# A change to a kernel

A Trainium2 kernel in Tile. Each change is traced through the code before it is run; then its result is given, and at the end why.

## The inputs

From the reference program:

~~~python
D_MODEL = 1024
BATCH = 1
SEQ = 512
DEPTH = 1
N_META = 16
D_SSD = D_MODEL
D_CONF = D_MODEL
D_MIX = D_SSD + D_CONF
SSD_HEADDIM = 64
SSD_HEADS = D_SSD // SSD_HEADDIM
SSD_GROUPS = 4
SSD_HPG = SSD_HEADS // SSD_GROUPS
SSD_STATE = 128
SSD_CONV = 4
SSD_CHUNK = 128
D_XBC = D_SSD + 2 * SSD_GROUPS * SSD_STATE
CONF_KERNEL = 31
D_IN = D_SSD + D_XBC + SSD_HEADS + 2 * D_CONF
PEER_HEADS = 8
PEER_NKEYS = 128
PEER_EXPERTS = PEER_NKEYS * PEER_NKEYS
PEER_DKEY = 256
PEER_TOPK = 16
PEER_BLOCK = 256
EPS = 1e-5
HEAD_DIM = 64
N_Q_HEADS = 8
N_KV_HEADS = 2
Q_REP = N_Q_HEADS // N_KV_HEADS
ATTN_WIDTH = N_Q_HEADS * HEAD_DIM
KV_WIDTH = N_KV_HEADS * HEAD_DIM
WINDOW = 128
ATTN_BLOCK = 128
N_GMLP_GROUPS = 8
GMLP_WIDTH = D_MODEL - ATTN_WIDTH
GMLP_GROUP_DIM = GMLP_WIDTH // N_GMLP_GROUPS
CHUNK = 128
MIX_WIDTH = ATTN_WIDTH + GMLP_WIDTH
IN_WIDTH = ATTN_WIDTH + 2 * KV_WIDTH + 2 * GMLP_WIDTH
N_EXPERTS = 32
TOP_K = 4
D_FF = D_MODEL
SWIGLU_LIMIT = 7.0
SWIGLU_ALPHA = 1.702
def setup_inputs(seed=0):
    out = dict(first_inputs(seed))
    for name, value in second_inputs(seed + 1).items():
        if name != "x":
            out[name + "_2"] = value
    return out
def setup_inputs(seed=0):
    import zlib
    import numpy as np
    out = dict(_drawn_inputs(seed))
    spreads = {}
    factors = {'ssd_conv_b': 2.778,
     'ssd_D': 10.657,
     'conf_conv_b': 3.146,
     'conf_ln_g': 2.779,
     'conf_ln_b': 5.152,
     'b_in_2': 3.62,
     'sinks_2': 49.815,
     'ln_v_g_2': 6.527,
     'ln_v_b_2': 24.121,
     'b_spatial_2': 4.153,
     'b_router_2': 4.347,
     'b_gate_2': 8.0,
     'b_up_2': 8.0,
     'b_down_2': 6.364,
     'ln2_b_2': 2.852,
     'ssd_norm_w': 2.751,
     'norm_ffn_w': 2.884,
     'b_out_2': 2.699}
    for name, (base, spread) in spreads.items():
        noise = np.random.default_rng([zlib.crc32(name.encode()), seed]).standard_normal(out[name].shape)
        drawn = base * np.exp(spread * noise) if base else spread * noise
        out[name] = __import__('jax').numpy.asarray(drawn.astype(out[name].dtype))
    for name, factor in factors.items():
        out[name] = (out[name] * factor).astype(out[name].dtype)
    return out
~~~

## The kernel

This version passes the check below. Parts that the changes do not touch are left out, as marked.

~~~python
from contextlib import ExitStack
import numpy as np
import concourse.bass as bass
import concourse.tile as tile
from concourse import mybir
F32 = mybir.dt.float32
F32R = mybir.dt.float32r
BF = mybir.dt.bfloat16
I32 = mybir.dt.int32
U32 = mybir.dt.uint32
AF = mybir.ActivationFunctionType
OP = mybir.AluOpType
# ... lines 13 to 30 left out
def layout(i):
# ... lines 32 to 37 left out
    for j in range(8):
        cols.append(np.arange(3088 + 128 * j, 3088 + 128 * (j + 1)))
        cols.append(np.arange(4112 + 128 * j, 4112 + 128 * (j + 1)))
    cols.append(np.arange(2048, 3072))
    cols.append(np.arange(1024, 2048))
# ... lines 43 to 69 left out
    for n in ("gate", "up", "down"):
# ... lines 71 to 83 left out
FUSE, GF = 104, 3.0
# ... lines 85 to 89 left out
class K:
# ... lines 91 to 94 left out
    def pool(self, st, name, bufs=1, space=None, side=None):
# ... lines 96 to 98 left out
        return st.enter_context(self.tc.tile_pool(name=name, bufs=bufs, **kw))
# ... lines 100 to 172 left out
    def phase_a(self):
# ... lines 174 to 177 left out
        mid = self.pool(st, "mid")
        xbc = mid.tile([128, 16, 528], F32, name="xbc")
        zt = mid.tile([128, 4, 1024], F32, name="zt")
        dts = mid.tile([128, 5, 16], F32, name="dts")
        dta = mid.tile([128, 5, 16], F32, name="dta")
        nacs, ea, dd, cd = (mid.tile([128, 5, 16], F32, name=q) for q in ("nacs", "ea", "dd", "cd"))
# ... lines 184 to 209 left out
        def wsplit(i):
            if i < 40:
                HL[i] = self.split(ip, W.pop(i), [128, 1024], "w", bufs=3, lo_eng=nc.gpsimd)
            elif i < 42:
                ks = slice(4 * (i - 40), 4 * (i - 39))
                w = W.pop(i).rearrange("p (k f) -> p k f", k=4)
# ... lines 216 to 277 left out
        def tap():
            while dve:
                g = dve.pop(0)
# ... lines 281 to 293 left out
        def offload(n):
            while n and pool:
                c = next(pool[0], None)
                if c is None:
                    pool.pop(0)
# ... lines 299 to 311 left out
        def chunk(i):
            hi, lo = HL.pop(i)
# ... lines 314 to 319 left out
        def conf(j, pa, pg):
# ... lines 321 to 338 left out
            def on_pool():
# ... lines 340 to 354 left out
                summed.append(j)
                yield 1
            dve.append(on_dve())
            pool.append(on_pool())
# ... lines 359 to 391 left out
        for n in range(2):
            pz = [self.bank("pz") for _ in range(4)]
            for kk in range(4):
# ... lines 395 to 398 left out
                hi, lo = HL.pop(i)
# ... lines 400 to 493 left out
        XT, BT, CB, XD, XW, LL, SS, Y = {}, {}, {}, {}, {}, {}, {}, {}
        def trans(c):
# ... lines 496 to 498 left out
            for q in (2, 0, 1):
                if q == 2 and c == 4:
                    continue
# ... lines 502 to 529 left out
        def state(c):
            n = SP5[c][2]
            Sn = SS[c + 1] = sp.tile([128, 1024], F32, name="S", bufs=2)
            S = SS.get(c)
            for g in range(2):
# ... lines 535 to 540 left out
                if S is None:
                    nc.vector.tensor_copy(Sn[:, gs], p)
                else:
                    nc.gpsimd.tensor_mul(v3(Sn)[:, 8 * g:8 * g + 8], v3(S)[:, 8 * g:8 * g + 8],
                                         bc(cd, c)[:, 8 * g:8 * g + 8])
                    nc.vector.tensor_add(Sn[:, gs], Sn[:, gs], p)
        def ymm(c, g):
            _, o, n = SP5[c]
            L = LL.pop((c, g))
# ... lines 550 to 600 left out
        at = [0]
# ... lines 602 to 608 left out
        def csteps(n):
            while at[0] < min(n, 28):
# ... lines 611 to 621 left out
                w = CF.pop(i)
# ... lines 623 to 868 left out
    def gather_tile(self, xn, t, idx, gate):
        nc, A = self.nc, self.A
        hs = self.h[:, t]
        seq = [("d", 0)]
        for hd in range(8):
            seq += [("d", hd + 1)] if hd < 7 else []
            seq += [("u", hd)]
        items = [(c, hd, k) for c, hd in seq for k in range(16)]
        act, bufs = {}, {}
        issued = 0
        for i, (c, hd, k) in enumerate(items):
# ... lines 880 to 886 left out
            u = bufs.pop(i)
            if c == "d":
                if k == 0:
                    act[hd] = self.a_pool.tile([128, 16], F32, name="act", bufs=4)
                nc.vector.scalar_tensor_tensor(u, u, 1.0, xn, op0=OP.mult, op1=OP.mult, accum_out=act[hd][:, k:k + 1])
# ... lines 892 to 898 left out
    def phase_b(self):
# ... lines 900 to 912 left out
        with ExitStack() as st:
# ... lines 914 to 925 left out
            seq = [A["w_q"][j] for j in range(16)] + [A["w_dT"][b] for b in range(FUSE)]
            ups = [A["w_up"][b * 128:(b + 1) * 128] for b in range(128)]
            for b in range(FUSE, 129):
                seq += [A["w_dT"][b]] if b < 128 else []
                seq += [ups[b - 1]] if b > FUSE else []
            seq += ups[:FUSE]
            at = [0]
            def wload(i):
                if i < len(seq):
                    W[i] = bp.tile([128, 1024], F32, name="wf", bufs=4)
                    nc.sync.dma_start(W[i], seq[i])
            def wsplit(i):
                if i < len(seq):
                    HL[i] = self.split(bp, W.pop(i), [128, 1024], "ws", bufs=3, lo_eng=nc.gpsimd)
            def weights():
# ... lines 941 to 944 left out
                return HL.pop(i)
# ... lines 946 to 952 left out
            with ExitStack() as s2:
# ... lines 954 to 963 left out
                xn = [xn0] + [qx.tile([128, 1024], F32, name="xn", bufs=2) for t in range(2)]
                def tsplit(t, q):
                    ts = slice(t * 128, (t + 1) * 128)
                    self.transpose_split(xh[:, :, ts], xl[:, :, ts], xn[t], (q,))
                def norm(t):
                    nc.vector.scalar_tensor_tensor(xn[t], h[:, t], ss[:, t:t + 1], fw, op0=OP.mult, op1=OP.mult)
# ... lines 970 to 978 left out
                def sumsq(t):
                    sq = xn[t] if t < 3 else qp.tile([128, 1024], F32, name="junk")
# ... lines 981 to 998 left out
                xn.append(qx.tile([128, 1024], F32, name="xn", bufs=2))
# ... lines 1000 to 1007 left out
                def first16(j):
# ... lines 1009 to 1011 left out
                    qT = QT.pop(j)
# ... lines 1013 to 1019 left out
                for j in range(16):
                    hi, lo = weights()
                    p = PQ.pop(j, None)
# ... lines 1023 to 1040 left out
            up = None
            v3 = lambda x: x.rearrange("p (b t) -> p b t", t=16)
            def load_g(j):
                GT[j] = up.tile([128, 24, 128], F32, name="G", bufs=2)
                nc.sync.dma_start(GT[j], self.gmap[:, :, j * 128:j * 128 + 128].rearrange("b p f -> p b f"))
            def load_s(j):
                if j < FUSE // 4:
                    S = up.tile([128, 2, 2, 384], F32, name="S", bufs=3)
                    for q in range(4):
                        ST[4 * j + q] = S[:, q // 2, q % 2]
                    nc.sync.dma_start(S.rearrange("p b c t -> p b (c t)"),
                                      self.smap[2 * j:2 * j + 2].rearrange("b p f -> p b f"))
            def ua(b):
                a = up.tile([128, 384], F32, name="ua", bufs=2)
                j = b % 8
                nc.vector.tensor_mul(v3(a), v3(ST.pop(b)), GT[b // 8][:, :, j * 16:(j + 1) * 16])
                return a
            def act(b):
                AA[b] = self.split(up, ua(b), [128, 384], "ua", bufs=3)
# ... lines 1060 to 1073 left out
            for b in range(FUSE):
# ... lines 1075 to 1079 left out
                if up is None and take(side, 3.3 if b < 12 else SR):
                    sr.close()
                    up = self.pool(sr, "up", side="right")
                if up is not None and FUSE // 8 not in GT and b > FUSE - 8:
# ... lines 1084 to 1119 left out
            junk = lambda: up.tile([128, 24, 128], F32, name="G", bufs=2).rearrange("p a b -> p (a b)")[:, :1024]
            rest = [(b, ua(b)) for b in (FUSE - 2, FUSE - 1)]
            for b, a in rest:
                AA[b] = self.split(up, a, [128, 384], "ua", bufs=3)
# ... lines 1124 to 1154 left out
    def cw_split(self, i, dst=None):
# ... lines 1156 to 1160 left out
        w = self.CW.pop(i)
# ... lines 1162 to 1184 left out
    def split(self, pool, src, shape, tag, bufs=2, hi_eng=None, lo_eng=None):
# ... lines 1186 to 1218 left out
    def phase_c(self):
# ... lines 1220 to 1230 left out
        WO = [tuple(wo[0].tile([128, 8, 512], F32R, name=n) for n in ("c_oh0", "c_ol0"))]
# ... lines 1232 to 1274 left out
        def qk(j):
# ... lines 1276 to 1278 left out
            hi, lo = HL.pop(i)
# ... lines 1280 to 1386 left out
        def attn_b(t):
            mh, ml = mix[t] = tuple(rp.tile([128, 8, 128], F32R, name=n, bufs=2) for n in ("c_mh", "c_ml"))
            sm = SM.pop(t)
# ... lines 1390 to 1401 left out
            def pv(i):
                j0, q = grp[i]
                pT = PT.pop(i)
# ... lines 1405 to 1427 left out
        def sgu_b(t):
            mh, ml = mix[t]
            sq = SG.pop(t)
# ... lines 1431 to 1448 left out
        def ln(t):
            r, s = R.pop(t)
            junk = rp.tile([128, 1024], BF, name="c_junk", bufs=1)
            self.ln_tail(rp, h[:, t], r, s, l1g, l1b, junk)
        def store(t):
# ... lines 1454 to 1475 left out
        WO.append(tuple(op.tile([128, 8, 512], F32R, name=n) for n in ("c_oh1", "c_ol1")))
# ... lines 1477 to 1482 left out
        attn_s(2)
        attn_b(0)
        sgu_b(0)
        attn_e(2)
        load_row(l1g, "l1g")
        load_row(l1b, "l1b")
        for k in range(4):
            wout(1, k)
        outp(0, 0)
        attn_b(1)
        sgu_b(1)
        attn_n(2)
        for k in range(4, 8):
            wout(1, k)
        outp(1, 0)
        attn_s(3)
        attn_e(3)
        outp(0, 1)
        ln(0)
        sgu_a(2)
        attn_n(3)
        attn_b(2)
        outp(1, 1)
        store(0)
        sgu_b(2)
        ln(1)
        RT = [self.route(rp, t) for t in range(4)]
        go = lambda t: next(RT[t], None)
        go(0)
        sgu_a(3)
        store(1)
        outp(2, 0)
        go(0)
        attn_b(3)
        go(1)
        sgu_b(3)
        outp(2, 1)
        go(0)
        ln(2)
        go(1)
        outp(3, 0)
        go(1)
        go(2)
        outp(3, 1)
        go(2)
        s6.close()
        s1.close()
        self.open_weights()
        store(2)
        ln(3)
        go(2)
        go(3)
        store(3)
        self.wsplit()
        go(3)
        self.wsplit()
        go(3)
        st.close()
    def early_x(self, t):
        nc = self.nc
        m = self.em[t]
        nc.vector.tensor_scalar(m, self.io128r, self.rank[:, t, 0:1], self.oh[:, t, 0:1], op0=OP.is_equal, op1=OP.mult)
        if t < 2:
            return
        if t == 2:
            self.px = [self.bank("px0"), self.bank("px1")]
        for q in range(0 if t == 2 else 3, t + 1):
            for k in range(8):
                nc.tensor.matmul(self.px[k // 4][:, k % 4 * 128:k % 4 * 128 + 128], self.h[:, q, k * 128:(k + 1) * 128],
                                 self.em[q], start=(q == 0 and k % 4 == 0), stop=(q == 3 and k % 4 == 3))
    def open_weights(self):
        self.wst = ExitStack()
        self.wfp = self.pool(self.wst, "mwf")
        self.wsp = self.pool(self.wst, "mws")
        self.wring = [self.wfp.tile([128, 2, 1024], F32, name=f"m_wf{i}") for i in range(10)]
        big, small = list(range(2, NBIG)), list(range(NBIG, 32))
        self.order = [0, 1]
        while big or small:
            self.order += [q.pop(0) for q in (small, big) if q]
        n = len(self.order)
# ... lines 1563 to 1569 stand in the diff
        self.wfree, self.wq, self.wahead = list(self.wring), [], 0
        self.wnext()
    def pos_of(self, i):
# ... lines 1573 to 1578 stand in the diff
        t = self.wring.pop(0)
        self.wring.append(t)
        return t
    def wnext(self):
        while self.wseq and self.wfree:
            m, i, q = self.wseq.pop(0)
            w = self.wfree.pop(0)
            src = self.A["e_" + m]
            e = self.pos_of(i)
            if e < D0:
                src = src[e, q].rearrange("k p f -> p k f")
            else:
                if e not in self.perm:
                    self.perm[e] = self.nc.values_load(self.ptab[0:1, e:e + 1], engines=[mybir.EngineType.SP],
                                                       min_val=0, max_val=31)
                src = src[bass.ds(self.perm[e], 1), q].rearrange("o k p f -> p (o k) f")
            self.nc.sync.dma_start(w, src)
            self.wq.append([w, self.is_big(i), q % 2 or m == "gate", None, self.is_wide(i)])
    def wsplit(self):
        nc = self.nc
        e = next((e for e in self.wq if e[1] and e[3] is None), None)
        if e is None or self.wahead == WAHEAD:
            return
        w = e[0]
        wh = self.wsp.tile([128, 2, 1024], F32R, name="m_wh", bufs=WAHEAD)
        wl = self.wsp.tile([128, 2, 1024], F32R, name="m_wl", bufs=WAHEAD)
        for k2 in range(2):
            nc.scalar.copy(wh[:, k2], w[:, k2])
            eng = nc.gpsimd if e[2] and k2 else nc.vector
            eng.tensor_tensor(wl[:, k2], w[:, k2], wh[:, k2], op=OP.subtract)
        e[3] = (wh, wl, w)
        self.wahead += 1
        if not e[4]:
            self.wfree.append(w)
            self.wnext()
    def wtake(self):
        return self.wq.pop(0)
    def wdone(self, e):
        if e[1]:
            self.wahead -= 1
        if not e[1] or e[4]:
            self.wfree.append(e[0])
            self.wnext()
        self.wsplit()
    def route_init(self, st):
        nc = self.nc
        c = self.rtp = self.pool(st, "rtp")
        self.io128r = c.tile([128, 128], F32, name="io128r")
        nc.gpsimd.iota(self.io128r, pattern=[[1, 128]], base=0, channel_multiplier=0,
                       allow_small_or_imprecise_dtypes=True)
        self.negc = c.tile([128, 128], BF, name="negc")
        self.rt = c.tile([128, 8, 32], F32, name="rt")
        nc.sync.dma_start(self.rt, self.A["w_rt"].rearrange("p (k e) -> p k e", e=32))
        self.io32 = c.tile([128, 32], F32, name="io32")
        nc.gpsimd.iota(self.io32, pattern=[[1, 32]], base=0, channel_multiplier=0, allow_small_or_imprecise_dtypes=True)
        self.tok = c.tile([128, 4], I32, name="tok")
        nc.gpsimd.iota(self.tok, pattern=[[128, 4]], base=0, channel_multiplier=1)
        self.oh = c.tile([128, 4, 32], F32, name="oh_e")
        self.gates = c.tile([128, 4, 4], F32, name="gates")
        self.dest = c.tile([128, 4, 4], I32, name="dest")
        self.place = c.tile([128, 4, 4], F32, name="place")
        self.gov = c.tile([128, 4, 4], F32, name="gov")
        self.rank = c.tile([128, 4, 32], F32, name="rank")
        self.ohk = c.tile([128, 4, 4, 32], F32, name="ohk")
        self.rows = c.tile([128, 32], I32, name="rows")
        self.scat, self.man = [], None
        self.io512 = c.tile([128, 32], F32, name="io512")
        nc.gpsimd.iota(self.io512, pattern=[[512, 32]], base=0, channel_multiplier=0, allow_small_or_imprecise_dtypes=True)
        self.em = [c.tile([128, 128], F32, name=f"em{t}") for t in range(4)]
        self.nblk = c.tile([1, 66], I32, name="nblk")
        self.ptab = c.tile([1, 32], I32, name="ptab")
        self.pos = c.tile([128, 32], F32, name="pos")
        self.cnt = c.tile([128, 32], F32, name="cnt")
        self.tokf = c.tile([128, 1], F32, name="tokf")
        nc.vector.tensor_copy(self.tokf, self.tok[:, 0:1])
    def zero_init(self, b):
        nc = self.nc
        if b == 0:
            nc.gpsimd.dma_start(self.rowtab[:16384].rearrange("(p f) o -> p (f o)", p=128), self.zero.bitcast(I32))
            nc.gpsimd.dma_start(self.rowtab[16384:], self.zero[:, :1].bitcast(I32))
    def route(self, cp, t):
        nc = self.nc
        hT = []
        for q in range(2):
            pt = self.bank("pt")
            hT.append(cp.tile([128, 4, 128], F32, name="r_hT", bufs=2))
# ... lines 1665 to 1691 left out
        slot = cp.tile([128, 32], F32, name="r_slot", bufs=2)
# ... lines 1693 to 1701 left out
        for k in range(4):
# ... lines 1703 to 1707 left out
            self.scat.append(i)
# ... lines 1709 to 1757 left out
        scr = mp.tile([128, 1024], F32, name="m_y", bufs=2)
# ... lines 1759 to 1771 left out
        scr2 = mp.tile([128, 1024], F32, name="m_y", bufs=2)
        I = scr2.rearrange("p (e f) -> p e f", f=32)[:1]
# ... lines 1774 to 1779 left out
        nc.vector.tensor_tensor(U, U, I, op=OP.mult)
# ... lines 1781 to 1784 left out
        nc.vector.tensor_reduce(V, I, axis=AX.X, op=OP.add)
# ... lines 1786 to 1842 left out
    def spread_y(self, c, y, stop=True):
        ps = []
        r = y.shape[0]
        for n in range(2):
            ps.append(self.bank("pc"))
# ... lines 1848 to 1896 left out
    def phase_d(self, out):
        nc, A, h, tc = self.nc, self.A, self.h, self.tc
        with ExitStack() as st:
# ... lines 1900 to 1904 left out
            bias = {"gate": bgu[:, :512], "up": bgu[:, 512:], "down": bdn}
# ... lines 1906 to 1911 left out
            S = {}
            N = len(self.order)
            def bload(*ms):
                bf = mp.tile([128, 1024], F32, name="m_y", bufs=2)
# ... lines 1916 to 1930 left out
            def split_x(xg):
                x = xb.pop(0)
# ... lines 1933 to 1938 left out
            def small_x(xg):
                x = xsm.pop(0)
# ... lines 1941 to 1945 left out
            def small_h(hid):
                x = xsm.pop(0)
# ... lines 1948 to 1953 left out
            def free(x):
                (xb if isinstance(x, tuple) else xsm).append(x)
            def fetch(i):
                if i < N:
                    pos = self.order[i]
                    if self.is_big(i):
                        S["xg"] = gather(self.rows[:, pos:pos + 1])
                    else:
                        S["xg"] = gather(self.rows[:64, pos:pos + 1], 64)
            def xnext(i):
                if i < N:
                    S["xn"] = (split_x if self.is_big(i) else small_x)(S["xg"])
                    if self.is_wide(i) or not self.is_big(i):
                        pick(i)
                    if self.is_wide(i):
                        S["xg"] = gather(S["oidx"][:64], 64)
                    else:
                        fetch(i + 1)
            def xwide(i):
                if i < N and self.is_wide(i):
                    S["xw"] = small_x(S["xg"])
# ... lines 1975 to 1989 left out
            def gemm(x, m, i, mid, xw=None):
                pos, big = self.pos_of(i), self.is_big(i)
                ps = [fb.pop(0) for _ in range(2 if big else 1)]
                pw = fb.pop(0) if xw is not None else None
                for q in range(4):
# ... lines 1995 to 2002 left out
                    for f in mid.get(q, ()):
                        f()
                    if (i or m == "down") and m != "gate":
                        next(later, None)
                if big:
                    for n in range(2):
                        r = slice(64 * n, 64 * n + 64)
                        nc.tensor.matmul(ps[n], selr[r, pos:pos + 1].to_broadcast([64, 128]), bias[m][r],
                                         start=False, stop=True)
                else:
                    small_bias(ps[0], m, pos)
                if pw is not None:
                    small_bias(pw, m, pos)
                    return ps, pw
                return ps
            def hidden(pg, pu, big):
                def run():
                    hid = S["hid"] = mp.tile([128, 1024], F32, name="m_hid", bufs=1)
                    for n in range(2 if big else 1):
                        self.act_fn(mp, hid[:, n * 512:(n + 1) * 512], pg[n], pu[n])
                    fb.extend([*pg, *pu])
                return run
            def hid_t(big):
                return lambda: S.__setitem__("ht", (split_x if big else small_h)(S["hid"]))
            def evict(ps, big):
                y = mp.tile([128, 1024], F32, name="m_y", bufs=2)
                for n in range(2):
                    if big:
                        nc.scalar.copy(y[:, n * 512:(n + 1) * 512], ps[n])
                    else:
                        nc.scalar.copy(y[:64, HN[n][1]], ps[0][HN[n][0]])
                fb.extend(ps)
                return y
            def extra():
                at = nc.values_load(self.nblk[0:1, 65:66], engines=[mybir.EngineType.SP], min_val=0, max_val=16256)
                idx = S["oidx"] = mp.tile([128, 1], I32, name="o_idx")
                nc.sync.dma_start(idx, self.rowtab[bass.ds(at, 128)])
            def rest():
                yield from self.dispatch(mp)
                yield
                for t in range(4):
                    nc.gpsimd.tensor_scalar(h[:, t], h[:, t], ALPHA, None, op0=OP.mult)
                    yield
                    yield from self.spread(self.em[t], cm, t)
                    yield
            later = rest()
            for q in (0, 64):
                nc.vector.tensor_add(self.zero[q:q + 64, 32:64], self.ident[q:q + 64, q:q + 32],
                                     self.ident[q:q + 64, q + 32:q + 64])
            nc.vector.memset(sels[0], 0.0)
            nc.vector.memset(blk, 0.0)
            for q in (0, 64):
                nc.vector.memset(blk[q:q + 64, q:q + 64], 1.0)
            nc.vector.memset(sels[1], 0.0)
            x = xb.pop(0)
            for q in range(2):
                p4 = self.px[q].rearrange("p (j f) -> p j f", f=128)
                ks = slice(4 * q, 4 * q + 4)
                nc.scalar.copy(x[0][:, ks], p4)
                nc.vector.tensor_sub(x[1][:, ks], p4, x[0][:, ks])
            banks = [self.bank("pd") for _ in range(8)]
            fb, tb = banks[:6], banks[6:]
            def bank(name):
                tb.append(tb.pop(0))
                return tb[-1]
            self.bank = bank
            cm = self.rt[:, :4].rearrange("p k e -> p (k e)")
            bg = bload("gate", "up")
            pend = []
            def store():
                while pend:
                    dst, y = pend.pop(0)
                    nc.sync.dma_start(dst, y)
            self.rank_experts(mp, selr, *sels)
            ht = None
            for i in range(N):
                big = self.is_big(i)
                if i == 0:
                    mid = {0: [lambda: S.__setitem__("rt", self.load_rows(mp)), extra],
                           2: [lambda: bprep(bgu, bg)],
                           3: [lambda: self.rows_tail(S["rt"], sels[0]), lambda: fetch(1)]}
                elif self.is_wide(i - 1):
                    S["act"]()
# ... lines 2086 to 2091 stand in the diff
                def up(mid):
                    U = gemm(x, "up", i, mid, xw)
                    if wide:
                        S["act"], S["actw"] = hidden(G[0], U[0], True), hidden([G[1]], [U[1]], False)
                        free(xw)
# ... lines 2097 to 2102 stand in the diff
                    before = self.is_big(i - 1)
                    if i == N - 1:
                        mid = {0: [S["act"]], 2: [lambda: S.__setitem__("hn", small_h(S["hid"]))]}
                    else:
                        mid = {1: [lambda: xnext(i + 1)], 3: [lambda: xwide(i + 1)]}
                    ht = S["ht"]
                    pos = self.order[i - 1]
                    if self.is_wide(i - 1):
                        D, Dw = gemm(ht, "down", i - 1, mid, S["hw"])
                        free(S["hw"])
                    else:
                        D = gemm(ht, "down", i - 1, mid)
                    free(ht)
                    S["y"] = evict(D, before)
                    n, r = (128, 128 * pos) if before else (64, 64 * (pos + NBIG))
                    pend.append((self.ybuf[r:r + n], S["y"][:n]))
# ... lines 2119 to 2124 stand in the diff
                    else:
                        mid = {0: [store]}
                    up(mid)
                    x = S["xn"]
            store()
            for t in range(4):
                for k in range(4):
                    if k % 2 == 0:
                        w = self.wfree.pop(0) if self.wfree else self.wsp.tile([128, 2, 1024], F32R, name="m_wh", bufs=WAHEAD).bitcast(F32)
                    yg.append(w[:, k % 2])
                    nc.gpsimd.indirect_dma_start(
                        out=w[:, k % 2], out_offset=None, in_=self.ybuf,
                        in_offset=bass.IndirectOffsetOnAxis(ap=self.dest[:, t, k:k + 1], axis=0))
            l2b = self.row(mp, "l2b", "m_y", bufs=2)
            l2g = self.row(mp, "l2g", "m_hid", bufs=1)
            dg = mp.tile([128, 6, 128], F32, name="m_xg", bufs=1)
            for i, (t, k) in enumerate(PK):
                nc.vector.tensor_scalar(dg[:, i], self.ident, self.gates[:, t, k:k + 1], None, op0=OP.mult)
            D = gemm(S["hn"], "down", N - 1, {})
            y = evict(D, False)[:64]
            tb[:] = [b for b in banks if b not in D] + list(D)
            s = self.rt[:, 4, :8].rearrange("p (t n) -> p t n", n=2)
            O = [self.wfree.pop(0) for _ in range(2)]
            def total(t):
                for k in range(4):
                    if (t, k) in PK:
                        continue
                    nc.vector.scalar_tensor_tensor(h[:, t], yg[4 * t + k], self.gates[:, t, k:k + 1], h[:, t],
                                                   op0=OP.mult, op1=OP.add)
                    yield
                parts = [(dg[:, i], yg[4 * t + k]) for i, (a, k) in enumerate(PK) if a == t]
                yield from self.combine(PC[t], parts, t, s[:, t])
            stat = lambda t: self.last_stat(t, s[:, t], O[t // 2][:, t % 2])
            fin = lambda t: self.last_out(out, t, O[t // 2][:, t % 2], l2g, l2b)
            def both(big, small):
                for i, _ in enumerate(big):
                    for _ in range(6 if i else 1):
                        next(small, None)
                for _ in small:
                    pass
            PC = [self.spread_y(self.em[t], y, t == 0) for t in range(4)]
            both(total(0), iter(()))
            for t in range(1, 4):
                both(total(t), stat(t - 1))
                fin(t - 1)
            self.last_tile(out, 3, s[:, 3], O[1][:, 1], yg[4], l2g, l2b)
            self.man.close()
            self.overflow(mp, xb, gather, mm, s, out)
        self.wst.close()
    def overflow(self, mp, xs, gather, mm, s, out):
        nc, A, tc = self.nc, self.A, self.tc
        ds = bass.ds
        n = nc.values_load(self.nblk[0:1, 0:1], min_val=0, max_val=32)
        with tc.For_i(0, n, 1) as i:
            e = nc.values_load(self.nblk[0:1, ds(i + 1, 1)], min_val=0, max_val=31)
            at = nc.values_load(self.nblk[0:1, ds(i + 33, 1)], min_val=0, max_val=16383)
            idx = mp.tile([128, 1], I32, name="o_idx")
            nc.sync.dma_start(idx, self.rowtab[ds(at, 128)])
            x = xs[0]
            self.transpose_split(*x, gather(idx))
            def biased(m, x):
                b = mp.tile([128, 1024], F32, name="m_y", bufs=2)
                nc.sync.dma_start(b, A["b_" + m][ds(e, 1)].to_broadcast([128, 1024]))
                ps = [self.bank("pm0"), self.bank("pm1")]
                for q in range(4):
                    w = self.wtile()
                    nc.sync.dma_start(w, A["e_" + m][ds(e, 1), q].rearrange("o k p f -> p (o k) f"))
                    wh = self.wsp.tile([128, 2, 1024], F32R, name="m_wh", bufs=WAHEAD)
                    wl = self.wsp.tile([128, 2, 1024], F32R, name="m_wl", bufs=WAHEAD)
                    for k2 in range(2):
                        nc.scalar.copy(wh[:, k2], w[:, k2])
                        nc.vector.tensor_sub(wl[:, k2], w[:, k2], wh[:, k2])
                    mm(ps, x, wh, wl, q, True)
                for n in range(2):
                    ns = slice(n * 512, (n + 1) * 512)
                    nc.vector.tensor_add(b[:, ns], ps[n], b[:, ns])
                return b
            g = biased("gate", x)
            u = biased("up", x)
            hid = mp.tile([128, 1024], F32, name="m_hid", bufs=1)
# ... lines 2205 to 2234 left out
def kernel(**inputs):
# ... lines 2236 to 2239 left out
    A = {n: nc.dram_tensor(f"in_{n}_dram", a.shape, mybir.dt.from_np(a.dtype), kind="ExternalInput").ap()
# ... lines 2241 to 2246 left out
~~~

## The check

Each version is built for the chip and then run in the instruction-level simulator with its race detector on. The run must end, and the outputs must be finite and agree with the reference within bounds. A version can fail by a data race, a semaphore race, a deadlock, NaN or inf, wrong values, a read of memory that it has not written, or a refusal by the build. The simulator fills memory that was never written with NaN and refuses most reads of bytes that still belong to an earlier tile. Tile gives a tile its slot at its first write; tiles of one tag take their slots in the order in which the code first writes them, while other ready work may be reordered; a deadlock over slots is found when the kernel is built.

## Change 1, to the kernel above

~~~diff
--- before.py
+++ after.py
@@ -1563,7 +1563,7 @@
         seq = []
         for i in range(n):
             g, u, d = [("gate", i)], [("up", i)], [("down", i - 1)] if i else []
-            seq += g + u + d if i == n - 1 else g + d + u
+            seq += g + u + d if self.late(i) else g + d + u
         seq.append(("down", n - 1))
         self.wseq = [(m, i, q) for m, i in seq for q in range(4)]
         self.perm = {}
@@ -1573,6 +1573,8 @@
         return self.order[i]
     def is_big(self, i):
         return self.order[i] < NBIG
+    def late(self, i):
+        return i > 1 and not self.is_big(i)
     def is_wide(self, i):
         return self.order[i] == 2
     def wtile(self):
@@ -2086,6 +2088,9 @@
                     mid = {0: [hid_t(True), S["actw"]], 2: [lambda: S.__setitem__("hw", small_h(S["hid"]))]}
                 else:
                     mid = {0: [S["act"]], 2: [hid_t(self.is_big(i - 1))]}
+                upmid = [store]
+                if self.late(i) and i < N - 1:
+                    upmid.append(mid.pop(2)[0])
                 wide = self.is_wide(i)
                 xw = S["xw"] if wide else None
                 G = gemm(x, "gate", i, mid, xw)
@@ -2097,6 +2102,9 @@
                     else:
                         S["act"] = hidden(G, U, big)
                     free(x)
+                late_up = self.late(i) and i < N - 1
+                if late_up:
+                    up({0: upmid})
                 if i == N - 1:
                     up({0: [store]})
                 if i:
@@ -2119,6 +2127,9 @@
                     if self.is_wide(i - 1):
                         pend.append((self.ybuf[YEND - 64:], evict([Dw], False)[:64]))
                 if i < N - 1:
+                    if late_up:
+                        x = S["xn"]
+                        continue
                     if i == 0:
                         mid = {0: [lambda: S.__setitem__("bd", bload("down"))], 2: [lambda: xnext(1)],
                                3: [lambda: bprep(bdn, S["bd"])]}
~~~

### Trace

1. The diff, hunk by hunk.
 - `open_weights`: the load order puts `g + u + d` wherever `late(i)` holds, not only at `n - 1`. It touches `wseq`, and through it the ten-tile ring and `m_wh`/`m_wl`.
 - New `late(i)`: `i > 1 and not self.is_big(i)`.
 - Gate setup: for a late `i` below N-1, `mid.pop(2)[0]` moves from the gate into `upmid`, after `store`.
 - After `def up`: a late iteration calls `up({0: upmid})` before the down gemm. This touches `fb`, `xsm`, `S["act"]` and `pend`.
 - End of iteration: a late iteration sets `x = S["xn"]` and continues.

2. Order table. `order` starts `[0, 1]`, then alternates small and big: i=2 is NBIG (small), i=3 is 2 (wide), i=4 is NBIG+1 (small), i=5 is 3 (big), and so on. N is 32. NBIG is not printed. Index N-1 must be small: the untouched code uses `small_h(S["hid"])` and `evict(D, False)` for it.

3. Does consumption match `wseq`?
 - i=0: gate, up. i=1: gate 1, down 0, up 1, since `late(1)` is false.
 - i=2: load g2, u2, d1; code gate 2, up 2, down 1.
 - i=3: load g3, d2, u3; code gate, down, up.
 - i=31: `late(31)` is true because it is small, giving g, u, d. The code takes `if i == N - 1: up(...)` before down; `late_up` is false there, so up runs once. Then down 30, and down 31 after the loop.
 Every take meets its own weights.

4. Can `wtake` meet a big entry not yet split? The longest small run between bigs is now g_i plus u_i, eight entries.
 - Normal case, u_{i-1} then eight smalls then d_{i-1}: split bigs leave the ring, so ten slots hold eight smalls and two d pieces. Each `wdone` of a small calls `wnext` and `wsplit`, so d pieces are split well before d starts.
 - Wide case, i=4: u3 keeps its tiles until `wdone`, because `e[4]` is set. At the start of u3 the ring is 4 + 6 smalls. After three pieces are done nine later entries are in: the eight smalls' places are covered once u3[1] is released, and d3[0] is loaded once u3[2] is. d3[1] comes in as u3[3] finishes, and the remaining d3 pieces as g4 pieces finish. Eight small `wdone` calls separate u3 from d3, so splits are ready.
 - d3 followed by g5: both big, d3 held until done, 4 + 4 + 2 in ten.
 `wahead` never exceeds WAHEAD, so an `m_wh` slot is requested only after an earlier holder's matmuls are traced. The weight ring does not starve.

5. Are there enough PSUM banks in `fb` (six)?
 - i=2: G1 and U1 hold four, two free. Gate 2 takes one, leaving 1; `S["act"]` returns four, 5; up 2 takes one, 4; down 1 takes two, 2; evict returns them, 4.
 - i=3 wide: gate takes three, 1; act returns G2 and U2, 3; down 2 takes one and returns it, 3; up takes three, 0.
 - i=4: `S["act"]()` runs before the gate and returns four; gate 4, 3 left; `actw` returns two, 5; up 4, 4; down 3 takes 2+1, 1; after both evicts, 4.
 - Small tail: G and U hold two, four free; gate 3, act 5, up 4, down 3, act 5, and after evict 6.
 `fb.pop(0)` never meets an empty list.

6. Moved hidden split: who writes `S["ht"]` and `S["hw"]` before they are read? At i=2 gate q=0 runs `S["act"]`, which writes `S["hid"]`; up q=0 runs `store` then `hid_t`; only then does `ht = S["ht"]` follow. At i=4 `mid` is `{0: [hid_t(True), S["actw"]], 2: [small_h -> hw]}`: `hid_t(True)` reads the wide hid before `actw` allocates the one-buffer `m_hid` again, and the popped `small_h` reads the second hid in up 4. Each list at key 2 has one element, so `[0]` loses nothing. `mid` captured the old `S["act"]`/`S["actw"]` before `up` overwrites `S["act"]`, and the next trip reads the new one.

7. Closure of `x`. `up` reads `x` when called; a late trip calls it before `x = S["xn"]`, and `S["xn"]` is set in down's `mid` 1. So gate and up use the same operand. `free(x)` now comes before down, so with `xnext(i+1)` only ht(i-1) and xn(i+1) (plus xw at i=2 and hw at i=4) are held, one fewer than before. The refill writes `x`'s tile after up's matmuls in traced order, and the dependency tracking orders them.

8. Does `pick(i+1)` disturb a bias? Its lines are left out. It is called in `xnext(i+1)`, in down i-1 before that gemm's bias, as before. Up i's bias now falls after `pick(i)` and before `pick(i+1)`, the same interval as gate i's bias. Nothing is read at a newly later state.

9. `pend` and `m_y`, two buffers. Stores in a late trip now precede the evict.
 - i=2: `store` finds `pend` empty; y1 is appended. i=3: down 2 appends y2; up 3 stores both. Two tiles, two slots.
 - i=4: `pend` empty at up; down 3 appends y3 and the `YEND - 64` tile. i=5 is big, not late: down 4 calls `evict`, a third `m_y`, before `store` in up 5. Three tiles live over two slots.
 Is that a deadlock? y4's first write waits for y3's slot, whose last accessor is the store DMA traced later. That DMA needs only y3's evict and writes its own `ybuf` rows; it uses neither y4, its bank, nor up 5's output. Other ready work may be reordered, so the store can be scheduled ahead of the blocked evict, which then gets its slot. No cycle closes. The cost is a delay on ScalarE.

10. Values in `pend`: the row offset is computed from `self.order[i - 1]` at append time, and the tile is captured in the tuple, so a late store still goes to the right rows. The tail keeps one pending tile per trip; the `store()` after the loop flushes down 30's before the gathers from `ybuf` are traced.

11. `later` advances once per q in every down and in every up but up 0, whichever comes first; the count per trip from i=1 on is eight either way, so it has advanced equally by the end. Its inner lines are left out; it draws banks from `tb`, which `fb` never touches.

12. `perm`: gate i is still the first use of each expert, at the same place in `wseq`, so `values_load` of `ptab` is not needed for an earlier item. At the tail, four pieces of down N-1 are still loaded when `yg` pops `wfree`, as before.

13. Weighing. Order, banks, operands and hidden tiles all close. The riskiest access is y4's evict at i=5 with y3 and the wide tile unstored; it is closed by `pend.append((self.ybuf[r:r + n], S["y"][:n]))`, whose DMA depends only on an already written tile. A slot deadlock there is the remaining doubt. The forecast is a pass.

Verdict before the run: it passes the check (chance of passing: 80 in 100).

### Result

The version deadlocked.

~~~text
DeadlockException: Deadlock detected!
Tile m_y_20535 (needed by I-20536, InstTensorCopy from kernel.py::2035) is waiting for a slot of tag 'm_y' (without tag= or offset=, a tile's tag is its name) of pool 'mp' (bufs=2); all of that tag's slots are held by m_y_20402, m_y_20405.
If the tiles on a line above must be live at the same time, raise bufs= for their tag or give some of them another tag.
  line 2254, in kernel: with tile.TileContext(nc) as tc:
~~~

## Trying a fix

Line 2035 counts to the small copy in `evict`; the two held `m_y` tiles fit y3 and the `YEND - 64` tile evicted at i=4, and the needed one y4 of down 4 at i=5. Step 9 counted these three tiles over two slots but relied on the later store being scheduled first. The message shows that no slot was freed. At i=4 `up({0: upmid})` runs `store` before both evictions, then `continue` leaves both in `pend`; the next `store` is traced in up 5, behind y4's `evict`. Weight loads on the same `nc.sync` queue likely close the cycle. One repair is to trace the stores before the next eviction. Flushing before `continue` does so for every late trip, including those leaving one tile pending.

~~~diff
--- before.py
+++ after.py
@@ -2129,4 +2129,5 @@
                 if i < N - 1:
                     if late_up:
+                        store()
                         x = S["xn"]
                         continue
~~~

Each late trip now ends with `pend` empty, and each big trip from i=1 on still stores in its up gemm, so at most y3 and the wide tile occupy the two `m_y` slots. The stores need only evictions of finished down gemms, whose weights were queued earlier. Gate, up, down order is kept. The remaining risk is another shortage or a disturbed bias in the left-out `small_bias` and `pick` lines, which the first deadlock could have hidden. Chance of passing: 80 in 100.

The patched version passed the check.

The run confirms that flushing before `continue` removes the deadlock; the queue path stays a guess resting on left-out lines, and the patched version was not run on a chip. It cures the fault for the check. "does so for every late trip" and "Each late trip now ends" miss i=31, flushed after the loop. Of the late trips only i=4 left two tiles pending, so the other flushes add unneeded order. `upmid`'s `store` finds `pend` empty, as it did before this patch. Freedom to defer these DMAs past the next gate and down is given up.

## Why change 1 failed

The rule, from the message and the printed code: a third tile needs a slot that the two others release only after their last access, here a DMA that the code writes later. Why that DMA could not be scheduled ahead is not named. Likely it sits behind weight loads on `nc.sync`, whose ring tiles wait for `nc.scalar.copy` splits behind the blocked evict.

The passing kernel ran `up` with `mid = {0: [store]}` after down 3 in the same trip, so at most two tiles waited.

On a chip. The build stops while the instructions are being ordered, so no program exists and nothing reaches a chip.

The trace in hindsight. Step 9 found the place, "Three tiles live over two slots", and then closed it wrongly with "No cycle closes." It looked only at the store's data inputs and assumed that the scheduler could lift this DMA over everything traced before it. It did not follow the `nc.sync` queue, which also carries `self.nc.sync.dma_start(w, src)`, or the ScalarE copies in `wsplit` written after the blocked evict. The count of three against `bufs=2` should have been the finding. Step 13 named the same place and still ranked it as mere doubt, resting on the `pend.append` line, which issues no DMA.

Step 4 also says of d3 and g5 "both big, d3 held until done" and counts 4 + 4 + 2 in ten. Of these two, d3 alone is wide and held; g5 is `order[5]`, position 3, and `if not e[4]` in `wsplit` frees its tiles at the split.

To carry over. When a change moves a deferred store relative to the evictions that fill its list, count the tiles of that tag written before the next store, including the trip that evicts twice. If the count exceeds `bufs`, do not rely on the scheduler lifting the later store past work on shared queues.
